# A change to a kernel

A Trainium2 kernel in Tile. Each change is traced through the code before it is run; then its result is given, and at the end why.

## The inputs

From the reference program:

~~~python
D_MODEL = 1024
BATCH = 1
SEQ = 1024
DEPTH = 1
RET_HEADS = 4
RET_DK = 256
RET_DV = 512
RET_CHUNK = 128
RET_QK_W = RET_HEADS * RET_DK
RET_V_W = RET_HEADS * RET_DV
ATT_GROUPS = ((128, 1), (512, 4), (2048, 16))
N_ATT_GROUPS = len(ATT_GROUPS)
ATT_HEADS_PER_GROUP = 4
ATT_HEAD_DIM = 128
ATT_GROUP_W = ATT_HEADS_PER_GROUP * ATT_HEAD_DIM
N_ATT_HEADS = N_ATT_GROUPS * ATT_HEADS_PER_GROUP
REL_BUCKETS = 32
REL_MAX_DIST = 2048
D_FF = 4 * D_MODEL
N_BRANCHES = 2
RMS_EPS = 1e-6
GN_EPS = 1e-5
ROPE_BASE = 10000.0
IN_SIZES = ([RET_QK_W, RET_QK_W, RET_V_W, RET_V_W]
            + [ATT_GROUP_W] * (3 * N_ATT_GROUPS)
            + [D_MODEL] * N_BRANCHES)
IN_COLS = sum(IN_SIZES)
IN_OFFSETS = [sum(IN_SIZES[:i + 1]) for i in range(len(IN_SIZES) - 1)]
kernel_name = "hybrid_retention_dilated_attn_block"
_drawn_inputs = setup_inputs
def setup_inputs(seed: int = 0) -> dict:
    key = jax.random.key(seed)
    ks = jax.random.split(key, 18)
    nrm = jax.random.normal
    f32 = jnp.float32
    return {
        "x": nrm(ks[0], (BATCH, SEQ, D_MODEL), f32),
        "c": nrm(ks[1], (BATCH, D_MODEL), f32),
        "w_ada": nrm(ks[2], (DEPTH, D_MODEL, 6 * D_MODEL), f32) * D_MODEL ** -0.5,
        "b_ada": nrm(ks[3], (DEPTH, 6 * D_MODEL), f32) * 0.02,
        "norm1_g": 1.0 + 0.02 * nrm(ks[4], (DEPTH, D_MODEL), f32),
        "w_in": nrm(ks[5], (DEPTH, D_MODEL, IN_COLS), f32) * D_MODEL ** -0.5,
        "rel_bias": nrm(ks[6], (REL_BUCKETS, N_ATT_HEADS), f32) * 0.5,
        "ret_gn_g": 1.0 + 0.02 * nrm(ks[7], (DEPTH, RET_V_W), f32),
        "ret_gn_b": 0.02 * nrm(ks[8], (DEPTH, RET_V_W), f32),
        "w_ret_out": nrm(ks[9], (DEPTH, RET_V_W, D_MODEL), f32) * RET_V_W ** -0.5,
        "w_att_out": nrm(ks[10], (DEPTH, ATT_GROUP_W, D_MODEL), f32) * ATT_GROUP_W ** -0.5,
        "w_o": nrm(ks[11], (DEPTH, D_MODEL, D_MODEL), f32) * D_MODEL ** -0.5,
        "norm2_g": 1.0 + 0.02 * nrm(ks[12], (DEPTH, D_MODEL), f32),
        "w_ff1": nrm(ks[13], (DEPTH, D_MODEL, D_FF), f32) * D_MODEL ** -0.5,
        "w_ff2": nrm(ks[14], (DEPTH, D_FF, D_MODEL), f32) * D_FF ** -0.5,
        "norm_f_g": 1.0 + 0.02 * nrm(ks[15], (D_MODEL,), f32),
    }
def setup_inputs(seed=0):
    import zlib
    import numpy as np
    out = dict(_drawn_inputs(seed))
    spreads = {}
    factors = {'norm1_g': 5.291,
     'ret_gn_g': 21.418,
     'ret_gn_b': 21.525,
     'norm2_g': 13.749,
     'norm_f_g': 21.063,
     'rel_bias': 14.762}
    for name, (base, spread) in spreads.items():
        noise = np.random.default_rng([zlib.crc32(name.encode()), seed]).standard_normal(out[name].shape)
        drawn = base * np.exp(spread * noise) if base else spread * noise
        out[name] = __import__('jax').numpy.asarray(drawn.astype(out[name].dtype))
    for name, factor in factors.items():
        out[name] = (out[name] * factor).astype(out[name].dtype)
    return out
~~~

## The kernel

This version passes the check below. Parts that the changes do not touch are left out, as marked.

~~~python
import itertools
import math
from contextlib import ExitStack
import numpy as np
import concourse.bass as bass
import concourse.tile as tile
from concourse import mybir
from concourse._compat import with_exitstack
F32 = mybir.dt.float32
F32R = mybir.dt.float32r
AF = mybir.ActivationFunctionType
ALU = mybir.AluOpType
# ... lines 13 to 15 left out
S = 1024
NK = D // P
H = 4
C = 128
NC = S // C
DV = 512
# ... lines 22 to 43 left out
class Steps:
# ... lines 45 to 50 left out
    def add(self, body, loads=(), manual=False):
        self.steps.append((list(loads), body, manual))
    def run(self, pre):
        nc = self.nc
        flat = [ld for loads, _, _ in self.steps for ld in loads]
        raws = {}
        state = {"issued": 0, "used": 0, "hold": len(flat)}
        def issue(hold=None):
            state["hold"] = hold or state["hold"]
            while state["issued"] < min(state["hold"], state["used"] + self.depth):
                i = state["issued"]
                raw = self.pool.tile([P, 1024], F32, tag="raw", name=f"raw{i}")
                src = flat[i][0]
# ... lines 64 to 69 left out
        def prepare(s, room, only=False):
# ... lines 71 to 73 left out
            while len(results[s]) < len(loads):
# ... lines 75 to 79 left out
                elif only:
# ... lines 81 to 83 left out
                results[s].append(prep(raws.pop(state["used"])))
                state["used"] += 1
                issue()
        pre(issue, lambda room: prepare(0, room), self.marks + [len(flat)])
        for s, (loads, body, manual) in enumerate(self.steps):
# ... lines 89 to 91 left out
            if manual:
# ... lines 93 to 106 left out
def block_kernel(ctx, tc, io, stop=None, dbg=None):
    nc = tc.nc
    ctx.enter_context(tc.manual_schedule())
    def fv(t):
        return t.bitcast(F32)
    dram = ctx.enter_context(tc.tile_pool(name="dram", bufs=1, space=bass.MemoryType.DRAM))
# ... lines 113 to 138 left out
    gnv = gnt[:, :32], gnt[:, 32:]
# ... lines 140 to 144 left out
    def split_w(raw):
        hi = whl.tile([P, 1024], F32R, tag="wh", name=raw.name + "h")
        lo = whl.tile([P, 1024], F32R, tag="wl", name=raw.name + "l")
        nc.scalar.copy(hi, raw)
# ... lines 149 to 151 left out
    def mm3(outs, w, xs, first, last, skip=False):
# ... lines 153 to 157 left out
        for o, (xh, xl) in zip(outs, xs):
            nc.tensor.matmul(o, wh, xh, start=False, stop=last, skip_group_check=skip)
# ... lines 160 to 164 left out
    class Blocks:
# ... lines 166 to 170 left out
        def prep(self, *items):
            for q, n in items:
# ... lines 173 to 184 left out
                kind = self.slots.pop(0)
                t = self.place(kind, f"{self.name}w{q}{n}")
                nc.scalar.copy(t[:, :512], src)
# ... lines 188 to 208 left out
        def post(self, q, n):
            a, d, b, c = self.ps[q]
            if n == "11":
                self.t[q] = self.temps(f"{self.name}t{q}")
                nc.scalar.copy(self.t[q][0], a)
# ... lines 214 to 219 left out
            elif n == "12":
                self.out(q, "11", a)
            elif n == "22":
                self.out(q, "21", c, u)
            elif n == "s4":
                self.out(q, "12", u, d)
        def run(self, items, sums, before=lambda q, n: None, after=lambda q, n: None, ahead=()):
            items_ahead = lambda i: i + 1 < len(items) and items[i + 1][1] in ahead
            for i, (q, n) in enumerate(items):
                before(q, n)
                self.mm(q, n)
                if n in ahead:
                    self.post(q, n)
                while sums and len(self.slots) > 1:
                    self.prep(sums.pop(0))
                if not items_ahead(i):
                    self.flush()
                if n not in ahead:
# ... lines 238 to 294 left out
    def startup(issue, prepare, limits):
# ... lines 296 to 301 left out
        xn = [x4(f"xn{b}") for b in range(NC)]
        for b in range(NC):
# ... lines 304 to 319 left out
        for b in range(NC):
# ... lines 321 to 333 left out
        first["lows"].pop(0)()
        mod1(1, (SH1,))
    def bias_rows(g):
# ... lines 337 to 339 left out
        nc.scalar.copy(r, ps)
# ... lines 341 to 355 left out
    def mod_load(i):
        return io["w_ada"][i], mod_prep(i)
    def h1_mods(k):
        sh = mods[:, SH1 + k:SH1 + k + 1]
        nc.vector.tensor_add(sh, sh, vec[:, VC_BADA + SH1 + k:VC_BADA + SH1 + k + 1])
        nc.vector.scalar_tensor_tensor(a1[:, k:k + 1], mods[:, SC1 + k:SC1 + k + 1], bs1[:, k:k + 1],
                                       vec[:, VC_N1 + k:VC_N1 + k + 1], op0=ALU.add, op1=ALU.mult)
    def h1_scale(k, j=None):
# ... lines 364 to 367 left out
        nc.scalar.activation(hh[k][:, ts], t, AF.Identity, bias=mods[:, SH1 + k:SH1 + k + 1])
# ... lines 369 to 396 left out
    R = {}
    def open_ret():
        x_ctx.close()
        R["p"] = ret_ctx.enter_context(tc.tile_pool(name="ret", bufs=1, reuse_waits="tile"))
        R["state"] = R["p"].tile([P, 2, DV], F32, name="state")
        R["sh"] = R["p"].tile([P, 2, DV], F32R, name="stateh")
        R["sl"] = R["p"].tile([P, 2, DV], F32R, name="statel")
    def etile(name, dt=F32):
        return R["p"].tile([P, 1024], dt, tag="E", bufs=11, name=name)
    y_d = dram.tile([P, 4, 8, 512], F32, name="y")
# ... lines 407 to 414 left out
    def copy_block():
        if copies:
            d, src, n, j = copies.pop(0)
            nc.sync.dma_start(d[n][j], io[src][WB[n], j])
            if n == "s3":
                quarter_sums(d, io[src], j)
    def quarter_sums(d, src, j):
        s1, s2, s3, s4 = (d[f"s{i}"][j] for i in (1, 2, 3, 4))
        def add(out, x):
            nc.gpsimd.dma_start(out, x, accum_op=ALU.add, max_dma_last_dim=8192)
        add(s1, src[3, j])
        add(s3, src[0, j])
        nc.gpsimd.dma_start(s2, s1)
        add(s2, src[0, j])
        nc.gpsimd.dma_start(s4, s2)
        add(s4, src[1, j])
    def dma_sum(out, x, y):
        flat = lambda t: t.rearrange("p a b -> p (a b)").rearrange("p (a b) -> p a b", b=2048)
        nc.gpsimd.dma_start(flat(out), flat(x))
        nc.gpsimd.dma_start(flat(out), flat(y), accum_op=ALU.add, max_dma_last_dim=8192)
    def gn_signs():
        for i, v in enumerate((VC_GNG, VC_GNB)):
            nc.vector.tensor_copy(gnv[i][:, :16], vec[:, v:v + 16])
            nc.vector.tensor_scalar_mul(gnv[i][:, 16:], vec[:, v:v + 16], -1.0)
    def result_sums():
        b11, b12, b21, b22 = (y_d[:, i] for i in range(4))
        dma_sum(yt_d["t1"], b11, b12)
        dma_sum(yt_d["t3"], b12, b22)
        dma_sum(yt_d["t2"], yt_d["t1"], b22)
        dma_sum(yt_d["t4"], yt_d["t2"], b21)
    hd = {}
    NG = H * NC
    qk_d = [dram.tile([P, 4, S], F32, name=f"qkd{h}") for h in range(H)]
    v_d = [dram.tile([P, NC, 2, DV], F32, name=f"vd{h}") for h in range(H)]
    def fetch(i):
        h, c = divmod(i, NC)
        if i > 1:
            hd["qk", i] = R["p"].tile([P, 4, C], F32, tag="qk", bufs=4, name=f"qk{h}{c}")
        elif i == 0:
            t = whl.tile([P, 1024], F32, tag="wl", name="qk01").rearrange("p (a b c) -> p a b c", a=2, b=4)
            for j in range(2):
                hd["qk", j] = t[:, j]
                nc.sync.dma_start(t[:, j], qk_d[0][:, :, j * C:(j + 1) * C])
        if i > 1:
            nc.sync.dma_start(hd["qk", i], qk_d[h][:, :, c * C:(c + 1) * C])
        if i > 0:
            v = R["p"].tile([P, 2, DV], F32R, tag="V", bufs=4, name=f"v{h}{c}")
        else:
            v = whl.tile([P, 1024], F32R, tag="wh", name="v00").rearrange("p (a b) -> p a b", a=2)
        hd["v", i] = v
        nc.sync.dma_start(fv(v), v_d[h][:, c])
    def flat(ps):
        return ps.rearrange("p a b -> p (a b)")
    def jit_qk(i):
        src = hd["qk", i]
        if i > 1:
            t = R["p"].tile([P, 2, 4, C], F32R, tag="j", bufs=3, name=f"j{i}")
        else:
            t = whl.tile([P, 1024], F32R, tag=("wh", "wl")[i], name=f"j{i}")
            t = t.rearrange("p (a b c) -> p a b c", a=2, b=4)
        nc.scalar.copy(t[:, 0], src)
        nc.gpsimd.tensor_sub(t[:, 1], src, fv(t[:, 0]))
        hd["j", i] = t
    def s_kt(i):
        p = R["p"]
        g = i
        h, c = divmod(g, NC)
        t = hd["j", g]
        ps = ps_s(f"sT{h}{c}")
        for i in range(2):
            nc.tensor.matmul(ps[:, :2 * C], t[:, 0, 2 + i, :], t[:, :, i, :], start=i == 0, stop=False,
                             skip_group_check=True)
            nc.tensor.matmul(ps[:, :C], t[:, 1, 2 + i, :], t[:, 0, i, :], start=False, stop=i == 1,
                             skip_group_check=True)
        pk = ps_s(f"kT{h}{c}", (P, 2, P)) if c < NC - 1 else None
        if pk is not None:
            for i in range(2):
                nc.tensor.transpose(pk[:, i, :], hd["qk", g][:, 2 + i], ident)
        sm = p.tile([P, C], F32, tag="sm", bufs=1, name=f"sm{h}{c}")
        smh = p.tile([P, C], F32R, tag="smh", bufs=2, name=f"smh{h}{c}")
        sml = p.tile([P, C], F32R, tag="sml", bufs=2, name=f"sml{h}{c}")
# ... lines 496 to 504 stand in the diff
            kl = p.tile([P, 2, P], F32R, tag="kl", bufs=1, name=f"kl{h}{c}")
# ... lines 506 to 511 stand in the diff
        if c == 0:
            hd["on", h] = [etile(f"on{h}{e}") for e in range(4)]
        for e in range(4):
# ... lines 515 to 531 stand in the diff
        nb = R["p"].tile([P, 1], F32, tag="nb", bufs=2, name=f"nb{h}{c}")
        nc.vector.scalar_tensor_tensor(nb, ba[:, 0:1], -1.0, gr, op0=ALU.mult, op1=ALU.mult)
        on = R["p"].tile([P, DV], F32, tag="on", bufs=2, name=f"onm{h}{c}")
        nc.scalar.activation(on, po, AF.Identity, scale=gr, bias=nb)
        hd["o", h, c] = on
    def chunk(h, c, ahead, w=None):
        p = R["p"]
        g = NC * h + c
        if g + 3 < NG:
            fetch(g + 3)
        if c % 4 == 0:
            hd["rgw"] = w
            hd["rgp"] = ps_mm(f"rg{h}{c}")
# ... lines 545 to 556 stand in the diff
            kh, kl = hd["k", g]
            kv = ps_mm(f"kv{h}{c}")
            for i in range(2):
# ... lines 560 to 577 stand in the diff
            for i in range(2):
                mm3([po], (t[:, 0, i, :], t[:, 1, i, :]), [(sh[:, i, :], sl[:, i, :])], i == 0, False)
# ... lines 580 to 586 stand in the diff
        ba = p.tile([P, 2], F32, tag="ba", bufs=2, name=f"ba{h}{c}")
        gr = p.tile([P, 1], F32, tag="gr", bufs=2, name=f"gr{h}{c}")
        nc.vector.bn_stats(bn, po)
        nc.vector.bn_aggr(ba, bn)
# ... lines 591 to 601 stand in the diff
    aq_d = {(p, g, a): dram.tile([P, S], F32, name=f"aqd{p}{g}{a}") for p in range(2) for g in range(3) for a in range(2)}
    h12_d = [dram.tile([P, 2, 512], F32, name=f"h12d{m}") for m in range(4)]
    av = {}
    def av_k(g, k, w):
        ws = slice((k % 2) * 512, (k % 2) * 512 + 512)
        if k == 0:
            av[g] = [ps_s(f"av{g}{c}") for c in range(NC)]
        if g == 0:
            parts = ((hh, 0), (hl, 0), (hh, 1)) if k == 0 else ((hh, 1), (hh, 0), (hl, 0))
            groups = (parts[:1], parts[1:2], parts[2:]) if k == 0 else (parts[:2], parts[2:])
        else:
            parts = ((hh, 1), (hh, 0), (hl, 0))
            groups = (parts,)
        for group in groups:
            for c in range(NC):
                for x, j in group:
                    nc.tensor.matmul(av[g][c], x[k][:, c * C:(c + 1) * C], w[j][:, ws], start=k == 0 and (x, j) == parts[0],
                                     stop=k == NK - 1 and (x, j) == parts[2], skip_group_check=True)
        for c in range(NC) if k == NK - 1 else ():
            if c % 2 == 0:
                t = x4(f"avo{g}{c}")
            o = t[:, DV * (c % 2):DV * (c % 2) + DV]
            nc.scalar.copy(o, av[g][c])
            nc.sync.dma_start(va_d[g][c * C:(c + 1) * C], o)
    def split_first(raw):
        hi = whl.tile([P, 1024], F32R, tag="wh", name=raw.name + "h")
        lo = whl.tile([P, 1024], F32R, tag="wl", name=raw.name + "l")
        nc.scalar.copy(hi, raw)
        first["lows"].append(lambda: nc.vector.tensor_sub(lo, raw, fv(hi)))
        return hi, lo
    split_first.weight = True
    def av_first(kk):
        def body(ahead, w):
            for k in (2 * kk, 2 * kk + 1):
                if k == 0:
                    for j, rb in enumerate(first["rb"]):
                        nc.scalar.copy(rb1[:, 512 * j:512 * j + 512], rb)
                if k % 2 == 0:
                    ahead(1)
                if k + 1 < NK:
                    h1_mods(k + 1)
                    h1_scale(k + 1)
                    if first["lows"]:
                        first["lows"].pop(0)()
                        h1_low(k + 1)
                        if k + 2 < NK:
                            mod1(k + 2)
                    elif k + 2 < NK:
                        mod1(k + 2, (SC1,))
                        h1_low(k + 1)
                        mod1(k + 2, (SH1,))
                    else:
                        h1_low(k + 1)
                if k in (6, 7):
                    avb_split(k - 6)
                av_k(0, k, w)
                if k == 3:
                    first["release"]()
                if k == 4:
                    for g in range(3):
                        nc.sync.dma_start(brow_d[g], bias_cut(rows, g)[:12])
                    avb_load(0)
                    avb_load(1)
                    for j in range(2):
                        avb_fetch(4, j)
                if k == 5:
                    for j in range(2):
                        avb_sum(j, "s1")
                    avb_load(2)
                    avb_load(3)
                if k == NK - 1:
                    for m in range(4):
                        nc.sync.dma_start(h12_d[m][:, 0], fv(hh[2 * m][:, 512:]))
                        nc.sync.dma_start(h12_d[m][:, 1], fv(hl[2 * m][:, 512:]))
                    sh = mods[:, SH1:SH1 + NK].rearrange("p (m j) -> p m j", j=2)
                    nc.vector.tensor_sub(dsh1, sh[:, :, 0], sh[:, :, 1])
        return body
    XA = {}
    for m in range(4):
        XA["11", m] = hh[2 * m][:, :512], hl[2 * m][:, :512]
# ... lines 682 to 684 left out
    def sums_of_h(name):
        low = None
        for m in range(4):
# ... lines 688 to 690 left out
            sh = mods[:, SH1 + k:SH1 + k + 1]
# ... lines 692 to 694 left out
            elif name == "t3":
                r = e1
                nc.vector.scalar_tensor_tensor(r, e1, dsh1[:, m:m + 1], o1, op0=ALU.add, op1=ALU.subtract)
            elif name == "t2":
                r = o1
                nc.vector.scalar_tensor_tensor(r, o1, sh, e0, op0=ALU.add, op1=ALU.add)
            else:
                r = o0
                nc.vector.scalar_tensor_tensor(r, o0, sh, o1, op0=ALU.add, op1=ALU.subtract)
# ... lines 704 to 709 left out
            nc.scalar.copy(hi, r)
# ... lines 711 to 740 left out
    def avb_split(m, j=None):
# ... lines 742 to 745 left out
        else:
            raw = AB.pop(("w", m) if j is None else ("w", m, j))
        hi, lo = avb_tile(n, "h", f"abh{n}"), avb_tile(n, "l", f"abl{n}")
        nc.scalar.activation(hi, raw, AF.Copy, scale=sign)
# ... lines 750 to 772 left out
    def avb_post(i, p):
# ... lines 774 to 778 left out
        if n in ("11", "s2"):
            nc.scalar.copy(r1, ps)
# ... lines 781 to 786 left out
        elif n == "s3":
            nc.vector.tensor_sub(r2, r2, ps)
        elif n == "22":
# ... lines 790 to 795 left out
    def av_blocks(ahead):
# ... lines 797 to 827 left out
    PAIRS = [{"r": r_pairs, "a": a_pairs, "g": g_pairs, "s": s_pairs}[i].pop(0) for i in "rsrarsrarsrarsraggagga"]
# ... lines 829 to 848 left out
    def a_out(q, n, x, y=None):
# ... lines 850 to 857 left out
        elif pair[0] == "a" and pair[1] == 2:
# ... lines 859 to 867 left out
        if n in ("12", "21"):
            if pair[0] == "g":
                dst = gate_d[GATES[2 * pair[1] + i]]
            elif pair[0] == "s":
                dst = srg_d[pair[1]][i]
            elif pair[0] == "a":
# ... lines 874 to 877 left out
    def rotate(q):
        _, t, h = PAIRS[q]
        u, v = BA.t[q]
        for hf in range(2):
            hs = slice(512 * hf, 512 * hf + 512)
# ... lines 883 to 891 left out
    gate_d = [dram.tile([P, S], F32, name=f"gated{i}") for i in range(16)]
    BA = Blocks("qa", XA, ["x"] * 4 + ["wh", "wl"] * 3, lambda kind: True, a_place, a_two, a_temps, a_out)
    def queries_keys(ahead):
# ... lines 895 to 898 left out
        while len(BA.slots) > 1:
            BA.prep(sums.pop(0))
# ... lines 901 to 905 left out
        def after(q, n):
# ... lines 907 to 912 left out
            if n == ORDER[-1] and PAIRS[q][0] == "r":
                while turns:
                    drain(turns.pop())
# ... lines 916 to 922 left out
        while turns:
            drain(turns.pop())
        values(ahead)
    VPLAN = {"11": ("11", 1, "a"), "12": ("21", 1, "b"), "s1": ("t1", 1, "c"), "s2": ("t2", -1, "a"),
             "s3": ("t3", -1, "a"), "22": ("t4", -1, "a"), "s4": ("22", 1, "c")}
    VSEQ = [(hp, n) for hp in range(2) for n in VPLAN]
    V = {"post": []}
    def v_place(i, part, j):
        name = f"vw{part}{i}{j}"
        return whl.tile([P, 1024], F32R, tag="w" + part, name=name) if i % 3 == 1 and i < 13 else x4(name, F32R)
    def v_load(i):
        hp, n = VSEQ[i]
        for j in range(2):
            lo = V["w", i, j] = v_place(i, "l", j)
            nc.sync.dma_start(fv(lo), wv_d[n][2 * hp + j])
    def v_w(i, j):
        lo, hi, sign = V["w", i, j], v_place(i, "h", j), float(VPLAN[VSEQ[i][1]][1])
        nc.scalar.activation(hi, fv(lo), AF.Copy, scale=sign)
        V["w", i, j] = hi, lo
        V["low", i, j] = lo, hi, sign
    def v_low(i, j):
        lo, hi, sign = V.pop(("low", i, j))
        if sign > 0:
            nc.vector.tensor_sub(lo, fv(lo), fv(hi))
        else:
            nc.vector.scalar_tensor_tensor(lo, fv(lo), -1.0, fv(hi), op0=ALU.mult, op1=ALU.subtract)
    def v_mm(i, p):
        hp, n = VSEQ[i]
        x, _, bank = VPLAN[n]
        new = n in ("11", "12", "s1")
        if new:
            V["ps", bank, p] = ps_s(f"v{bank}{hp}{p}")
        for m in range(4):
            xh, xl = (t[:, p * P:p * P + P] for t in XA[x, m])
            wh, wl = (t[:, 512 * (m % 2):512 * (m % 2) + 512] for t in V["w", i, m // 2])
            mm3([V["ps", bank, p]], (xh, xl), [(wh, wl)], new and m == 0, m == 3, True)
    def v_post(i, p):
        hp, n = VSEQ[i]
        ps = V["ps", VPLAN[n][2], p]
        if n == "11":
            V["r", p] = x4(f"vr{hp}{p}", F32R)
        r1, r2 = (fv(V["r", p])[:, 512 * j:512 * j + 512] for j in range(2))
        if n in ("11", "s2"):
            nc.scalar.copy(r1, ps)
            return
        if n == "s1":
            nc.scalar.mul(r2, ps, -1.0)
            return
        t = V["r", p].rearrange("p (a b) -> p a b", a=2)
        if n != "s4" and i > len(VSEQ) - 4:
            t = x4(f"vo{i}{p}", F32R).rearrange("p (a b) -> p a b", a=2)
        elif n != "s4":
            t = wraw.tile([P, 2, DV], F32R, tag="raw", name=f"vo{i}{p}")
        if n == "22":
            nc.scalar.mul(t[:, 0], ps, -1.0)
            nc.vector.scalar_tensor_tensor(t[:, 1], ps, -1.0, fv(t[:, 0]), op0=ALU.mult, op1=ALU.subtract)
        else:
            src, dst = {"12": (r1, r1), "s3": (r2, r2), "s4": (r1, r2)}[n]
            (nc.vector.tensor_sub if n == "s3" else nc.vector.tensor_add)(dst, src, ps)
            nc.scalar.copy(t[:, 0], dst)
            nc.vector.tensor_sub(t[:, 1], dst, fv(t[:, 0]))
        blk = {"12": "11", "s4": "12", "s3": "22", "22": "21"}[n]
        nc.sync.dma_start(v_d[2 * hp + int(blk[0]) - 1][:, p + 4 * (int(blk[1]) - 1)], fv(t))
    later_mods = [G1 + k for k in range(NK)] + [SH2 + k for k in range(NK)] + \
                 [SC2 + k for k in range(NK)] + [G2 + k for k in range(NK)]
    def v_mod(i):
        t, j = cs[:, i % 2], VMODS[i]
        nc.vector.scalar_tensor_tensor(t, t, 1.0, cb, op0=ALU.mult, op1=ALU.mult, accum_out=mods[:, j:j + 1])
        nc.vector.tensor_add(mods[:, j:j + 1], mods[:, j:j + 1], vec[:, VC_BADA + j:VC_BADA + j + 1])
    VMODS = [later_mods.pop(0) for _ in range(len(VSEQ) - 1)]
    def values(ahead):
        last = len(VSEQ) - 1
        for j in range(2):
            v_low(0, j)
        for i, (hp, n) in enumerate(VSEQ):
            if i + 2 <= last:
                v_load(i + 2)
            if i < last:
                nc.sync.dma_start(cs[:, i % 2], io["w_ada"][VMODS[i]])
            for p in range(4):
                v_mm(i, p)
                if V["post"]:
                    v_post(*V["post"].pop())
                V["post"].append((i, p))
                if p < 2 and i < last:
                    v_w(i + 1, p)
                    if p:
# ... lines 1010 to 1016 stand in the diff
                if i == last - 2 and p == 3:
                    first["release"]()
                if i == last - 1 and p in (1, 2):
                    jit_qk(p - 1)
                if i == last - 1 and p == 3:
                    ahead(2)
                if i == last and p == 0:
                    for m in range(4):
                        nc.gpsimd.dma_start(hh[2 * m][:, 512:], h12_d[m][:, 0])
                        nc.gpsimd.dma_start(hl[2 * m][:, 512:], h12_d[m][:, 1])
        v_post(*V["post"].pop())
        open_ret()
        for g in (1, 2):
            fetch(g)
        s_kt(0)
        banks(False)
    for kk in range(4):
        steps.add(av_first(kk), [(io["w_av"][kk], split_first)], manual=True)
    steps.mark()
    steps.add(av_blocks, manual=True)
    steps.add(queries_keys, manual=True)
    for h in range(H):
# ... lines 1039 to 1045 stand in the diff
    def open_att():
        ret_ctx.close()
        r0.close()
        A["r1"] = right_ctx.enter_context(tc.tile_pool(name="right1", bufs=1, side="right", reuse_waits="tile"))
        A["p"] = att_ctx.enter_context(tc.tile_pool(name="att", bufs=1, reuse_waits="tile"))
    def ring(name, dt=F32R):
        return A["p"].tile([P, 1024], dt, tag="ring", bufs=8, name=name)
    GW = (1920, 1536, 1024)
    def pslice(g, t, blk):
        if g == 0:
            return (t[:, 0:128], 1) if blk == 0 else (t[:, 128 + 256 * (blk - 1):128 + 256 * blk], 2)
        if g == 1:
            r, n = blk // 2, blk % 2
            return (t[:, 384 * r:384 * r + 128], 1) if n == 0 else (t[:, 384 * r + 128:384 * r + 384], 2)
        return t[:, 128 * blk:128 * (blk + 1)], 1
    def tok(g, blk):
        return slice(128 * blk, 128 * blk + 128)
    def keys(g, blk):
        if g == 0 and blk > 0 or g == 1 and blk % 2 == 1:
            return slice(128 * (blk - 1), 128 * (blk + 1))
        return tok(g, blk)
    def by_blocks(ps, g):
        v = flat(ps)
        if g == 1:
            return v.rearrange("p (n i r) -> p r n i", n=2, r=4)
        if g == 2:
            return v.rearrange("p (i r) -> p r i", r=8)
        return v
    def shaped(t, g):
        if g == 1:
            return t.rearrange("p (r n i) -> p r n i", r=4, n=2)
        if g == 2:
            return t.rearrange("p (r i) -> p r i", r=8)
        return t
    SB = {
        0: [[1, 2], [3, 4], [5, 6], [7, 0]],
        1: [[1, 3], [5, 7], [0, 2, 4, 6]],
        2: [[0, 1, 2, 3], [4, 5, 6, 7]],
    }
    def bias_load(pair):
        bt = A["p"].tile([P, 1280], F32, tag="bias", name=f"bias{pair}")
        A["bias"] = bt
        for g in range(3):
            for a in range(2):
                src = bias_d[g][2 * pair + a]
                if g < 2:
                    dst = bt[:, 512 * g + 256 * a:512 * g + 256 * a + 256]
                    off, w = 127, 256
                else:
                    dst = bt[:, 1024 + 128 * a:1024 + 128 * a + 128]
                    off, w = 255, 128
                ap = bass.AP(tensor=src.tensor, offset=src.offset + off, ap=[[383, 128], [1, w]])
                nc.sync.dma_start(dst, ap)
    def bias_of(g, a, full):
        bt = A["bias"]
        if g < 2:
            b = bt[:, 512 * g + 256 * a:512 * g + 256 * a + 256]
            return b if full else b[:, 128:256]
        return bt[:, 1024 + 128 * a:1024 + 128 * a + 128]
    def q_prep(pair, g, a):
        def prep(raw):
            hi, lo = ring(f"qh{pair}{g}{a}"), ring(f"ql{pair}{g}{a}")
            nc.scalar.mul(hi, raw, QSCALE)
            nc.vector.scalar_tensor_tensor(lo, raw, QSCALE, fv(hi), op0=ALU.mult, op1=ALU.subtract)
            A["q", g, a] = (hi, lo)
        return prep
    def k_split(pair, g, a, ps):
        hi, lo = ring(f"kh{pair}{g}{a}"), ring(f"kl{pair}{g}{a}")
        src, h_, l_ = by_blocks(ps, g), shaped(hi, g), shaped(lo, g)
        nc.scalar.copy(h_, src)
        nc.vector.tensor_sub(l_, src, fv(h_))
        A["k", g, a] = (hi, lo)
    def scores_gen(pair, g, a):
        p = A["p"]
        (qh, ql), (kh, kl) = A["q", g, a], A["k", g, a]
        t = p.tile([P, GW[g]], F32, tag=f"P{g}", bufs=2, name=f"P{pair}{g}{a}")
        A["P", g, a] = t
        for bank in SB[g]:
            ps = ps_s(f"sc{pair}{g}{a}{bank[0]}")
            col = 0
# ... lines 1126 to 1133 left out
            if all(x[1] == n for x in cols):
# ... lines 1135 to 1137 left out
                elif g == 1:
# ... lines 1139 to 1149 left out
    def scores_end(pair, g, a):
        p, t, st = A["p"], A["P", g, a], A["st"]
        if g == 0:
            nc.vector.reduce_max(st[:, g, 0:1, a], t[:, 0:128], axis=AX.X)
            nc.vector.reduce_max(st[:, g, 1:8, a], t[:, 128:].rearrange("p (b x) -> p b x", b=7), axis=AX.X)
        elif g == 1:
            tv = t.rearrange("p (r x) -> p r x", r=4)
            sv = st[:, g].rearrange("p (r n) x -> p r n x", n=2)
            nc.vector.reduce_max(sv[:, :, 0, a], tv[:, :, 0:128], axis=AX.X)
            nc.vector.reduce_max(sv[:, :, 1, a], tv[:, :, 128:384], axis=AX.X)
        else:
            nc.vector.reduce_max(st[:, g, :, a], t.rearrange("p (b x) -> p b x", b=8), axis=AX.X)
        ng = p.tile([P, 8], F32, tag="ng", bufs=2, name=f"ng{pair}{g}{a}")
        nc.vector.tensor_scalar_mul(ng, st[:, g, :, a], -1.0)
        for blk in range(8):
            v = pslice(g, t, blk)[0]
            nc.scalar.activation(v, v, AF.Exp, bias=ng[:, blk:blk + 1], accum_out=st[:, g, blk, 2 + a:3 + a])
    def v_rows(pair, g, j):
# ... lines 1168 to 1170 left out
        elif g == 1:
# ... lines 1172 to 1183 left out
    def v_split(pair, g):
        for j in range(2):
            lo = A["l", g, j]
            hi = v_tile(pair, g, j, "vh")
            nc.scalar.copy(hi, fv(lo))
# ... lines 1189 to 1195 left out
    def natural(t, g, x):
        if g == 0:
            ap = [[x, P], [P * x, 8], [1, x]]
        elif g == 1:
# ... lines 1200 to 1205 left out
    def stats_out(pair, g):
# ... lines 1207 to 1209 left out
        nc.sync.dma_start(natural(d, g, 4), blocks(A["st"][:, g], g))
        nc.sync.dma_start(A["stn"][:, g], natural(d, 0, 4))
    def weights(pair):
        p, st = A["p"], A["st"]
        stn = [st[:, 0], A["stn"][:, 1], A["stn"][:, 2]]
# ... lines 1215 to 1217 left out
        sm = p.tile([P, 8, 2], F32, tag="ssum", name=f"ssum{pair}")
# ... lines 1219 to 1226 left out
        nc.vector.tensor_add(sm, pr[:, 0], pr[:, 1])
        nc.vector.tensor_add(sm, sm, pr[:, 2])
        nc.vector.reciprocal(sm, sm)
        for g in range(3):
            nc.vector.tensor_mul(wt[:, g], wt[:, g], sm)
# ... lines 1232 to 1253 left out
    def pv_tr(pair, g, a, bank):
# ... lines 1255 to 1261 left out
        nc.scalar.copy(ph[:, :n], pt[:, :n])
# ... lines 1263 to 1282 left out
    def pv_end(pair, g, a, acc):
        f = flat(acc)
        sumt = A["P", 0, a][:, :1024]
        if g == 0:
            nc.scalar.copy(sumt, f)
# ... lines 1288 to 1291 left out
        if g == 2:
# ... lines 1293 to 1295 left out
            nc.scalar.copy(ah, sumt)
            nc.vector.tensor_sub(al, sumt, fv(ah))
            A["att", h] = (ah, al)
    def pv(pair, *groups):
# ... lines 1300 to 1310 left out
        for item in items:
# ... lines 1312 to 1315 left out
            if len(queue) == 3:
                yield mm(*queue.pop(0))
# ... lines 1318 to 1331 left out
    def att_step(pair, i):
        g, a = combos[i]
        def body(*args):
# ... lines 1335 to 1338 left out
            if i > 0:
                last = combos[i - 1]
                weave(gen, NK, scores_gen(pair, *last), len(SB[last[0]]), lag=2)
            elif pair == 0:
                args[0](1, True)
                normed(NG - 1)
                for _ in range(4):
                    next(gen)
                on_T(H - 1, NC - 2)
                on_T(H - 1, NC - 1)
                drain(gen)
                u_final(H - 1)
# ... lines 1351 to 1355 left out
            if i == 0:
                A["st"] = A["p"].tile([P, 3, 8, 4], F32, tag="st", name=f"st{pair}")
                bias_load(pair)
            k_split(pair, g, a, ps)
            if i > 0:
                scores_end(pair, *last)
                if last[1] == 1:
                    stats_out(pair, last[0])
        return body
    def cover_step(pair, n):
        i = COVER[pair][n]
        def body(*args):
# ... lines 1368 to 1377 left out
            elif n == 1:
                drain(at(gen, 4, lambda: v_split(pair, 0)))
            elif n == 2:
# ... lines 1381 to 1391 left out
            nc.scalar.activation(t, flat(ps), AF.Sigmoid)
            nc.sync.dma_start(gate_d[i], t)
        return body
    for pair in range(2):
        for i, (g, a) in enumerate(combos):
            steps.add(att_step(pair, i),
                      [wsplit(io["w_ak"][g * 4 + 2 * pair + a])] +
                      ([(aq_d[pair, *combos[i - 1]], q_prep(pair, *combos[i - 1]))] if i > 0 else []),
                      manual=i == pair == 0)
        for n in range(len(COVER[pair])):
            more = [(aq_d[pair, *combos[-1]], q_prep(pair, *combos[-1]))] if n == 0 else []
            steps.add(cover_step(pair, n), more + [wsplit(io["w_gate"][len(COVER[0]) * pair + n])], manual=n == 2)
# ... lines 1404 to 1406 left out
    def gate_step(w):
# ... lines 1408 to 1414 left out
        nc.scalar.activation(t, flat(ps), AF.Sigmoid)
# ... lines 1416 to 1423 left out
    def open_mh():
# ... lines 1425 to 1429 left out
        sh = mods[:, SH2:SH2 + NK].rearrange("p (m j) -> p m j", j=2)
        nc.vector.tensor_sub(dsh, sh[:, :, 0], sh[:, :, 1])
# ... lines 1432 to 1436 left out
    def att_out_step(j):
        def body(w):
# ... lines 1439 to 1454 left out
            for f in range(2):
# ... lines 1456 to 1458 left out
                nc.vector.tensor_mul(m, m, flat(ps))
# ... lines 1460 to 1463 left out
    Q = {"ps": {}, "post": [], "last": [], "todo": []}
    def r_x_load(i):
        n, c = RSEQ[i]
        b = RPLAN[n][0]
        src = y_d[:, YB.index(b)] if b in YB else yt_d[b]
# ... lines 1469 to 1471 left out
    def r_x(i, j):
        for m in (2 * j, 2 * j + 1):
            lo, hi, sign = Q["x", i, m], mh(f"rh{i}{m}"), float(RPLAN[RSEQ[i][0]][1])
            nc.scalar.activation(hi, fv(lo), AF.Copy, scale=sign)
            r_low(lo, hi, sign)
            Q["x", i, m] = hi, lo
    def r_low(*now):
        Q["last"].append(now)
        if len(Q["last"]) > 1 or not now:
            lo, hi, sign = Q["last"].pop(0)
# ... lines 1482 to 1485 left out
    def r_flush():
        while Q["last"]:
            lo, hi, sign = Q["last"].pop(0)
# ... lines 1489 to 1505 left out
    def r_w(i, s):
        lo, hi = Q["w", i, s], r_place(i, "h", s)
        nc.scalar.copy(hi, fv(lo))
# ... lines 1509 to 1520 left out
    def r_post(n, p):
# ... lines 1522 to 1532 left out
        if n in ("11", "s1", "s2"):
            nc.scalar.copy(dst, ps)
        else:
            (nc.vector.tensor_add if n == "12" else nc.vector.tensor_sub)(dst, dst, ps)
    def r_gate_load(blk):
        for j in range(2):
            t = G["mp"].tile([P, 2, 512], F32, tag="rl", bufs=2, name=f"ga{blk}{j}")
            for e in range(2):
                hf = int(blk[1]) - 1
                nc.sync.dma_start(t[:, e], gate_d[4 * j + 2 * e + int(blk[0]) - 1][:, 512 * hf:512 * hf + 512])
            Q["ga", blk, j] = t
    def r_final(blk, p):
        i, hf = 2 * p + int(blk[0]) - 1, int(blk[1]) - 1
        hs = slice(512 * hf, 512 * hf + 512)
# ... lines 1547 to 1554 left out
    def r_split(blk, p):
        i, hf = 2 * p + int(blk[0]) - 1, int(blk[1]) - 1
        m = G[1, i][:, 512 * hf:512 * hf + 512]
        if blk == "21":
            t = A["r1"].tile([P, S], F32R, tag="att", bufs=8, name=f"m{i}{hf}")
            hi, lo = t[:, :512], t[:, 512:]
        else:
            hi, lo = mh(f"mh{i}{hf}"), mh(f"ml{i}{hf}")
        nc.scalar.copy(hi, m)
        nc.vector.tensor_sub(lo, m, fv(hi))
        G["m", i, hf] = hi, lo
    DONE = {"s4": "12", "s3": "22", "12": "11"}
    def ret_out(ahead):
# ... lines 1568 to 1570 left out
        for i, (n, c) in enumerate(RSEQ):
# ... lines 1572 to 1578 left out
            for p in range(4):
                r_mm(i, p)
                if Q["post"]:
                    r_post(*Q["post"].pop())
# ... lines 1583 to 1586 left out
                elif p > 1 and i + 2 < len(RSEQ):
# ... lines 1588 to 1592 left out
                if i == len(RSEQ) - 1:
# ... lines 1594 to 1598 left out
                    if p == 1:
                        ahead(1)
# ... lines 1601 to 1608 left out
    steps.add(ret_out, manual=True)
# ... lines 1610 to 1623 left out
    def wo_step(hf, f):
        def body(w):
            if hf == 0 and f < 4:
                r_split("12", f)
                r_split("22", f)
            if hf == 0 and 0 < f < 5:
                w1_load((f - 1) % 2, 1 + (f - 1) // 2)
            if (hf, f) in EARLY:
                BF.prep(*EARLY[hf, f])
            if hf == 1 and f in (5, 6):
                w1_load(2, f - 4)
            hs = slice(512 * hf, 512 * hf + 512)
            ps = ps_s(f"wo{hf}{f}")
            ks = (0, 2, 4, 6, 1, 3, 5, 7)
            for k in ks:
                mm3([ps], wk(w, k), [G["m", k, hf]], k == 0, k == 7)
            if hf == 1 and f == 0:
                G["rs"] = rstd_rows(G["acc", "n20"], "n20", G["mp"])
            if hf == 1 and f == 1:
                G["rb"] = rstd_bcast(G["rs"], 0, 4, "n20")
            if hf == 1 and 1 < f < 7:
# ... lines 1645 to 1648 left out
            norm_acc(x, f, f"n2{hf}", G["mp"])
# ... lines 1650 to 1655 left out
    def h2_first(ks):
        def low():
            k, t, lo, hi = G.pop("h2low")
            nc.vector.scalar_tensor_tensor(lo, t, mods[:, SH2 + k:SH2 + k + 1], fv(hi), op0=ALU.add, op1=ALU.subtract)
        for k in ks:
# ... lines 1661 to 1663 left out
            nc.scalar.activation(hi, t, AF.Identity, bias=mods[:, SH2 + k:SH2 + k + 1])
# ... lines 1665 to 1670 left out
    for hf in range(2):
        for f in range(8):
            steps.add(wo_step(hf, f), [wsplit(io["w_o"][f])])
# ... lines 1674 to 1679 left out
    def w1_load(q, part):
        if q < 2:
            t = G["p"].tile([P, 1024], F32, tag="g1", bufs=8, name=f"w1r{q}{part}")
        elif q < 3:
# ... lines 1684 to 1698 left out
    def f_out(q, n, x, y=None):
# ... lines 1700 to 1709 left out
        if n in ("12", "21"):
# ... lines 1711 to 1713 left out
            elif i == 0:
# ... lines 1715 to 1717 left out
    def a_sums(q, part):
# ... lines 1719 to 1724 left out
        else:
            nc.vector.tensor_sub(r[:, 0], o[:, 512:], e[:, 512:])
            nc.vector.scalar_tensor_tensor(r[:, 1], M.pop(("t2", q)), -1.0, o[:, :512], op0=ALU.mult,
# ... lines 1728 to 1731 left out
    def x_split(name, m, src, pool, tag, bufs, k=None):
# ... lines 1733 to 1738 left out
        if k is None:
            nc.scalar.copy(hi, src)
            return lambda: nc.vector.tensor_sub(lo, src, fv(hi))
        sh = mods[:, SH2 + k:SH2 + k + 1]
        nc.scalar.activation(hi, src, AF.Identity, bias=sh)
        return lambda: nc.vector.scalar_tensor_tensor(lo, src, sh, fv(hi), op0=ALU.add, op1=ALU.subtract)
    def ff1(ahead):
# ... lines 1746 to 1860 left out
    def b_flush():
        if B["low"]:
            lo, src, hi = B["low"].pop()
            nc.vector.tensor_sub(lo, src, fv(hi))
    def b_split(hi, lo, src):
        nc.scalar.copy(hi, src)
# ... lines 1867 to 1886 left out
    def b_w(i, p):
# ... lines 1888 to 1895 left out
        elif n[0] == "s":
# ... lines 1897 to 1918 left out
    def second_ahead(n):
# ... lines 1920 to 1923 left out
        elif n == "s1":
# ... lines 1925 to 1928 left out
        elif n == "s3":
# ... lines 1930 to 1932 left out
        elif n == "12":
            for p in range(4):
                b_w(1, p)
        elif n == "22":
            b_load(1)
    def ff2_blocks(ahead):
        for i, (c, n) in enumerate(SEQ):
# ... lines 1940 to 1951 left out
            for p in range(4):
# ... lines 1953 to 1957 left out
                if B["post"]:
                    b_post(*B["post"].pop())
                B["post"].append((i, p))
                if i == len(SEQ) - 1 and p == 1:
                    b_flush()
                    ahead(1)
        b_flush()
        b_post(*B["post"].pop())
    def a_prep(t):
        def prep(raw):
            hi, lo = b_tiles(f"a{t}")
            nc.scalar.copy(hi, raw)
# ... lines 1970 to 1972 left out
    def ff2(c, j):
        def body(w):
            xs = [halves(*M["a", 4 * c + k]) for k in range(4)]
            for f in range(2):
                i = 2 * j + f
                ps = [ps_s(f"f2{c}{i}{hf}") for hf in range(2)]
                k4_mm(ps, w, f, xs)
                for hf in range(2):
                    x = G["x1", i][:, 512 * hf:512 * hf + 512]
                    nc.vector.scalar_tensor_tensor(x, ps[hf], mods[:, G2 + i:G2 + i + 1], x, op0=ALU.mult, op1=ALU.add)
# ... lines 1983 to 1985 left out
    def last_prep(j):
        def prep(raw):
            for f in range(2):
                src = raw[:, 512 * f:512 * f + 512]
                hi, lo = mh(f"wlh{j}{f}"), mh(f"wll{j}{f}")
                nc.scalar.copy(hi, src)
# ... lines 1992 to 2046 left out
    steps.add(ff1, manual=True)
    steps.add(ff2_blocks, manual=True)
# ... lines 2049 to 2122 left out
def pack(x, c, w_ada, b_ada, norm1_g, w_in, rel_bias, ret_gn_g, ret_gn_b,
         w_ret_out, w_att_out, w_o, norm2_g, w_ff1, w_ff2, norm_f_g):
    A = np.asarray
# ... lines 2126 to 2129 left out
    a = {
        "xT": np.ascontiguousarray(A(x)[0].T).reshape(NK, P, S),
        "c": A(c).reshape(1, D),
        "x": A(x)[0].reshape(NC, P, D),
# ... lines 2134 to 2172 left out
~~~

## The check

Each version is built for the chip and then run in the instruction-level simulator with its race detector on. The run must end, and the outputs must be finite and agree with the reference within bounds. A version can fail by a data race, a semaphore race, a deadlock, NaN or inf, wrong values, a read of memory that it has not written, or a refusal by the build. The simulator fills memory that was never written with NaN and refuses most reads of bytes that still belong to an earlier tile. Tile gives a tile its slot at its first write; tiles of one tag take their slots in the order in which the code first writes them, while other ready work may be reordered; a deadlock over slots is found when the kernel is built. The race detector takes semaphore waits and drains, with what follows from them, as order. Queue order serves between TensorE's matmuls and transposes, except in the row-tile case below; on another engine it does not order a compute instruction's write after an earlier compute instruction's read, whatever the distance. It also counts as data races, when nothing orders them, two engines on one PSUM bank and 32-partition quadrant, reads included; two matmuls from different row tiles of one tiling mode into one bank and quadrant; and two Pool instructions in which different Q7 cores both read or both write the same 16 partitions, the cores being counted from each operand's start partition. A wait on an engine's compute instruction covers its earlier compute instructions. Most reads of SBUF or PSUM bytes last written under another tensor's name are refused, padding included.

## Change 1, to the kernel above

~~~diff
--- before.py
+++ after.py
@@ -496,9 +496,6 @@
         nc.scalar.copy(sm, ps[:, :C])
         nc.vector.tensor_add(sm, sm, ps[:, C:2 * C])
         nc.vector.tensor_mul(sm, sm, decay[:, h * C:(h + 1) * C])
-        nc.scalar.copy(smh, sm)
-        nc.vector.tensor_sub(sml, sm, fv(smh))
-        hd["s", g] = (smh, sml)
         if pk is not None:
             kd = ct[:, CS_KDEC + h:CS_KDEC + h + 1]
             kh = p.tile([P, 2, P], F32R, tag="kh", bufs=1, name=f"kh{h}{c}")
@@ -506,6 +503,9 @@
             nc.scalar.mul(kh, pk, kd)
             nc.vector.scalar_tensor_tensor(flat(kl), flat(pk), kd, fv(flat(kh)), op0=ALU.mult, op1=ALU.subtract)
             hd["k", g] = (kh, kl)
+        nc.scalar.copy(smh, sm)
+        nc.vector.tensor_sub(sml, sm, fv(smh))
+        hd["s", g] = (smh, sml)
     def on_T(h, c):
         po = ps_s(f"oT{h}{c}", (P, 4, P))
         on = hd["o", h, c]
@@ -515,17 +515,21 @@
             nc.tensor.transpose(po[:, e, :], on[:, e * P:(e + 1) * P], ident)
         for e in range(4):
             nc.scalar.copy(hd["on", h][e][:, c * C:(c + 1) * C], po[:, e, :])
-    def u_final(h, es=range(4)):
-        for e in es:
-            i = h * 4 + e
-            t = hd["on", h][e]
-            for hf in range(2):
-                neg = 16 if hf == i % 2 else 0
-                b = t[:, 512 * hf:512 * hf + 512]
-                nc.scalar.activation(b, b, AF.Identity, scale=gnv[0][:, neg + i:neg + i + 1],
-                                     bias=gnv[1][:, neg + i:neg + i + 1])
-            nc.vector.tensor_mul(t, t, hd["srg", h, e])
-            nc.sync.dma_start(y_d[:, 2 * (i % 2):2 * (i % 2) + 2, i // 2], t.rearrange("p (t x) -> p t x", t=2))
+    def u_scaled(h, e):
+        i, t = h * 4 + e, hd["on", h][e]
+        for hf in range(2):
+            neg = 16 if hf == i % 2 else 0
+            b = t[:, 512 * hf:512 * hf + 512]
+            nc.scalar.activation(b, b, AF.Identity, scale=gnv[0][:, neg + i:neg + i + 1],
+                                 bias=gnv[1][:, neg + i:neg + i + 1])
+    def u_gated(h, e):
+        i, t = h * 4 + e, hd["on", h][e]
+        nc.vector.tensor_mul(t, t, hd["srg", h, e])
+        nc.sync.dma_start(y_d[:, 2 * (i % 2):2 * (i % 2) + 2, i // 2], t.rearrange("p (t x) -> p t x", t=2))
+    def u_final(h):
+        for e in range(4):
+            u_scaled(h, e)
+            u_gated(h, e)
     def normed(g):
         h, c = divmod(g, NC)
         po, ba, gr = hd["o", h, c]
@@ -545,12 +549,15 @@
         if c in (6, 7):
             hd["srg", h, c - 4] = etile(f"srg{h}{c - 4}")
             nc.sync.dma_start(hd["srg", h, c - 4], srg_d[h][c - 6])
-        if g + 2 < NG:
-            jit_qk(g + 2)
         ks = range(2 * (c % 4), 2 * (c % 4) + 2)
         late = int(c % 4 > 0)
+        gated = h > 0 and 0 < c < 5
         if g == 0:
             proj_mm(hd["rgp"], hd["rgw"], ks)
+        elif g + 2 < NG:
+            jit_qk(g + 2)
+        if gated:
+            u_scaled(h - 1, c - 1)
         vh, vl = hd["v", g][:, 0], hd["v", g][:, 1]
         st, sh, sl = R["state"], R["sh"], R["sl"]
         if c < NC - 1:
@@ -560,18 +567,19 @@
                 mm3([kv[:, i]], (kh[:, i, :], kl[:, i, :]), [(vh, vl)], True, True)
         if g > 0:
             proj_mm(hd["rgp"], hd["rgw"], ks[:late])
-        if g > 1:
-            on_T(*divmod(g - 2, NC))
         if c == 0:
             nc.vector.tensor_copy(flat(st), flat(kv))
         elif c < NC - 1:
             nc.vector.scalar_tensor_tensor(flat(st), flat(st), float(GAMMA[h] ** C), flat(kv),
                                            op0=ALU.mult, op1=ALU.add)
+        if g > 0:
+            normed(g - 1)
+        if gated:
+            u_gated(h - 1, c - 1)
+        if c % 4 < 3:
+            ahead(2)
         if g + 1 < NG:
             s_kt(g + 1)
-        if g > 0:
-            normed(g - 1)
-        ahead(2)
         po = ps_s(f"o{h}{c}")
         if c > 0:
             t = hd["j", g]
@@ -580,7 +588,8 @@
         mm3([po], hd["s", g], [(vh, vl)], c == 0, True)
         if c < NC - 1:
             nc.scalar.copy(flat(sh), flat(st))
-            nc.vector.tensor_sub(flat(sl), flat(st), fv(flat(sh)))
+        if g > 1:
+            on_T(*divmod(g - 2, NC))
         if g > 0:
             proj_mm(hd["rgp"], hd["rgw"], ks[late:])
         bn = p.tile([P, 6], F32, tag="bn", bufs=2, name=f"bn{h}{c}")
@@ -591,11 +600,14 @@
         nc.vector.tensor_add(gr, ba[:, 1:2], ct[:, CS_EPS + h:CS_EPS + h + 1])
         nc.gpsimd.tensor_tensor(gr, gr, mhalf[:, 0:1], op=ALU.pow)
         hd["o", h, c] = po, ba, gr
+        if c < NC - 1:
+            nc.vector.tensor_sub(flat(sl), flat(st), fv(flat(sh)))
         if c % 4 == 3:
             hd["srg", h, c // 4] = etile(f"srg{h}{c // 4}")
             nc.scalar.activation(hd["srg", h, c // 4], flat(hd["rgp"]), AF.Silu)
-        if h > 0 and 0 < c < 5:
-            u_final(h - 1, (c - 1,))
+            ahead(2)
+        if g == 0:
+            jit_qk(g + 2)
     def wsplit(ap):
         return ap, split_w
     va_d = [dram.tile([S, 512], F32, name=f"vad{g}") for g in range(3)]
@@ -1010,7 +1022,7 @@
                         v_low(i + 1, 0)
                 if p == 2 and i < last:
                     v_low(i + 1, 1)
-                if p == 3 and i > 0:
+                if p == (1 if i == last else 3) and i > 0:
                     v_mod(i - 1)
                 if i == last - 2 and p == 2:
                     fetch(0)
@@ -1039,7 +1051,7 @@
         for c in range(NC):
             steps.add((lambda h, c: lambda ahead, *w: chunk(h, c, ahead, *w))(h, c),
                       ([wsplit(io["w_rg"][2 * h + c // 4])] if c % 4 == 0 else []) +
-                      ([mod_load(later_mods.pop(0))] if c in ((1, 2, 3, 5, 6) if h < 3 else (1, 3, 5, 6)) else []), manual=True)
+                      ([mod_load(later_mods.pop(0))] if c in (1, 6, 7) or (c > 0 if h == 0 else c == 0) else []), manual=True)
     A = {}
     att_ctx = ExitStack()
     right_ctx = ExitStack()
~~~

### Trace

1. The diff, hunk by hunk:
 - `s_kt`: the `smh`/`sml` split moves below `kh`/`kl` (tags smh and sml, 2 slots each; kh and kl, 1 each).
 - `u_final` becomes `u_scaled` (two ScalarE activations in place on `hd["on", h][e]`) and `u_gated` (VectorE multiply, then a DMA to `y_d`).
 - `chunk`, first part: `jit_qk(g + 2)` moves after the rg projection, and for g = 0 to the end of the chunk; `u_scaled(h - 1, c - 1)` runs early when `gated`.
 - `chunk`, middle: `on_T(g - 2)` leaves its place before the state update; `normed(g - 1)`, `u_gated` and `ahead(2)` now come before `s_kt`.
 - `chunk`, late: `on_T(g - 2)` comes after the `po` matmuls; the `sl` subtraction moves after the statistics; `ahead(2)` moves behind the Silu at c % 4 == 3; `u_final(h - 1, (c - 1,))` is removed.
 - `values`: `v_mod(i - 1)` runs at p = 1 in the last trip.
 - `steps.add`: another set of chunks carries `mod_load`.

2. `smh`/`sml`. Do readers still find them? `hd["s", g + 1]` is set at the end of `s_kt(g + 1)` and read by `mm3([po], hd["s", g], ...)` one chunk later. `sm` has one slot, and its last reader still stands in the same `s_kt` call. This only reorders work between independent tiles.

3. `jit_qk`. At g = 0, j0 and j1 come from `values`; `s_kt(1)` reads j1. j2 is written at the end of chunk 0 and read by `s_kt(2)` in chunk 1. In chunk 1, j3 is written. In a middle trip, g = 10, j12 needs a third slot while j10 and j11 are live; j9 was last read by chunk 9's `mm3`. Three slots are enough. At g = 30 and 31 nothing is written in either version.

4. `sl` later. Does the next reader follow it? `mm3([po], ...)` of chunk g reads `sl` before chunk g rewrites it, and chunk g + 1 reads it afterwards. Within chunk g the new state is split after `po` has used the old one, as required, and `st` is not updated again until chunk g + 1.

5. `on` tiles (2 slots). In chunk g, `normed(g - 1)` writes onm(g−1) while onm(g−2) still awaits `on_T(g - 2)`. onm(g−3) was read by `on_T` in chunk g−1, so its slot is free. `hd["o", h, c]` for g−2 is already the normalized tile when `on_T` takes it. Two slots suffice.

6. PSUM. `po(g - 1)` is last read in `normed(g - 1)`, which now comes before `s_kt(g + 1)`. After it come sT(g+1), kT(g+1), o(g) and oT(g−2), four tiles. The slot count of `ps_s` is in left-out lines. Every release needed stands earlier in program order than the request, except o(g), which is held until `normed(g)` at the next chunk; no `ps_s` request in that chunk comes before it.

7. Who completes `hd["on", h - 1][e]` before `u_scaled` reads it? The tile is [P, 1024]; `on_T(h, c)` writes `[:, c * C:(c + 1) * C]`, 128 columns for each of c = 0..7. `on_T(*divmod(g - 2, NC))` is called in chunk g, so head 0's block 7 is written at g = 9, that is h = 1, c = 1.
 - `gated = h > 0 and 0 < c < 5` is first true at h = 1, c = 1, g = 9.
 - There `u_scaled(0, 0)` runs near the top of the chunk. With hf = 1 it takes `b = t[:, 512 * hf:512 * hf + 512]`, columns 512 to 1023, as input and output.
 - By g = 8 the calls `on_T(0, 0)` to `on_T(0, 6)` have written columns 0 to 895 only.
 - Columns 896 to 1023 are written by `on_T(0, 7)`, which in chunk 9 now stands after the `po` matmuls, below both `u_scaled` and `u_gated`.

8. Was this closed before? In the old chunk 9, `on_T(0, 7)` came before `s_kt`, and `u_final(0, (0,))` was the chunk's last call, so block 7 was in place. Both moves together reverse that order.

9. Can scheduling repair it? The dependence that Tile records follows the code order: the activation and the multiply read the columns first, and the later `nc.scalar.copy` from `po` becomes a write after those reads. Both ScalarE operations are also issued in that order. The read is early on every schedule.

10. What lies in columns 896 to 1023 of on00? It is the first `E` tile to be written (at g = 2), so its slot has had no earlier E tenant in the pool. Those bytes were never written, or were last written under a tensor of the closed pool that held the space. Either way the `u_scaled` read at g = 9 is of data that is not on00's. e = 1, 2, 3 run at c = 2, 3, 4, after `on_T(0, 7)`, and are complete.

11. E slots, 11. Head 0 takes 4 `on` and 4 `srg` tiles; head 1's four `on` tiles at g = 10 make 12. srg00 and on00 are released in chunk 9, srg01 and on01 in chunk 10 before `on_T(1, 0)`, so three slots more than needed are free and no cycle forms.

12. Loads. `later_mods` has 32 − 13 = 19 left. New count: 7 for h = 0, and c in (0, 1, 6, 7) for h = 1..3, that is 12; total 19, matching the old 5·3 + 4. Chunks with c = 4 at h = 0 and c = 0 at h > 0 now carry two loads, while `chunk` takes a single `w`. Which results `run` hands to a manual body is in left-out lines, so no finding rests on it.

13. `v_mod` at the last trip: `v_mod(12)` reads `cs[:, 0]`, whose load was issued in trip 12, and nothing refills it in trip 13. This is a move in time only.

14. Weighing. Step 7 is certain on every schedule: at chunk (1, 1) a ScalarE activation reads 128 columns of on00 before their first write. The simulator should stop there, before any output is compared. The two-load question of step 12 could stop the build earlier but is not decidable from the printed lines. The forecast is a refused read of memory not yet written under that tile.

Verdict before the run: it reads memory that it has not written, or goes out of bounds (chance of passing: 3 in 100).

### Result

The version read memory that it had not written, or went out of bounds.

~~~text
RuntimeError: Attempt to read data for sbuf tensor on00_5632 (id: 576) accessed memory that's potentially conflicting with
  - vwl130_5143 (line 255, id: 504)
~~~

## Trying a fix

Step 7 found this fault. The refused read is of `on00_5632` (id 576); the bytes still belong to `vwl130_5143` (line 255, id 504), the closed-pool tenant that step 10 allows for. The gating must follow `on_T(h - 1, 7)` for every head, so it starts one chunk later.

~~~diff
--- before.py
+++ after.py
@@ -552,5 +552,5 @@
         ks = range(2 * (c % 4), 2 * (c % 4) + 2)
         late = int(c % 4 > 0)
-        gated = h > 0 and 0 < c < 5
+        gated = h > 0 and 1 < c < 6
         if g == 0:
             proj_mm(hd["rgp"], hd["rgw"], ks)
@@ -558,5 +558,5 @@
             jit_qk(g + 2)
         if gated:
-            u_scaled(h - 1, c - 1)
+            u_scaled(h - 1, c - 2)
         vh, vl = hd["v", g][:, 0], hd["v", g][:, 1]
         st, sh, sl = R["state"], R["sh"], R["sl"]
@@ -576,5 +576,5 @@
             normed(g - 1)
         if gated:
-            u_gated(h - 1, c - 1)
+            u_gated(h - 1, c - 2)
         if c % 4 < 3:
             ahead(2)
~~~

At c = 2 all eight blocks of the previous head are written, and c = 2 to 5 still covers its four tiles. The new risk is tag E: at g = 10 eight tiles live, `u_gated(0, 0)` releases two, and `on_T(1, 0)` later in that chunk adds four, so ten of 11 are needed. The twelfth allocation waits only for earlier code. The two-load chunks evidently built. A fault hidden behind the refused read remains the main doubt. Chance of passing: 86 in 100.

The patched version passed the check.

The run confirms the order and that 11 E slots suffice; it was not run on a chip. The patch cures the fault: all eight blocks precede the first scaling. It gives up one chunk of earliness per gated tile. Calling `on_T(*divmod(g - 2, NC))` above `u_scaled` was another place, untested.

## Why change 1 failed

The deciding rule is the checker's: most reads of bytes last written under another tensor's name are refused, and this ScalarE activation's is one of them. Before the change, `on_T` stood before `s_kt`, and `u_final(h - 1, (c - 1,))` closed the chunk.

A chip would be harmed too (not run): by the code, `u_gated(0, 0)` sends 128 stale columns to `y_d` before `on_T(0, 7)` writes them, and nothing sends them again. Tile 0 of heads 1 and 2 has the same early read.

The trace in hindsight. The forecast was right, for the real cause, and step 7 decided it. Step 10 left the earlier tenant open: it is an `x4` tile, since `i < 13` fails at 13, likely from the pool that `open_ret` closes with `x_ctx`. One remark is false: step 1 says that `jit_qk(g + 2)` moves after the rg projection, but the `proj_mm` printed above it runs only at g = 0, and for g > 0 `jit_qk` still precedes every `proj_mm` of its chunk. No finding rests on it. Step 8 names both moves together, but the move of `u_scaled` alone already reverses its order with `on_T`: its new place also stands above the old place of `on_T`. Steps 6 and 12 left points to unprinted lines: the `ps_s` slot count and how `run` hands over two loads. The build got through to a simulator read, so neither stopped it, and the patched version, which passed, keeps two loads at c = 4 of head 0 and at c = 0 of later heads. Step 11 finds no cycle, and that holds, 12 less 4 being 8 of 11; in the patched version only two releases come first, in chunk 10, still before the four new tiles, which makes 10 of 11.

To carry over. When a pipelined change moves a consumer earlier or its producer later, find the trip that writes the last slice of each tile and check that every reader of that slice comes after that write.
